# A change to a kernel

A Trainium2 kernel in raw Bass. Each change is traced through the code before it is run; then its result is given, and at the end why.

## The inputs

From the reference program:

~~~python
D_MODEL = 1024
BATCH = 1
SEQ = 512
DEPTH = 2
DEC_BATCH = 8
DEC_SEQ = 1
PAST_LEN = 1024
PAGE_SIZE = 128
N_A_LAYERS = DEPTH // 2
N_B_LAYERS = DEPTH - N_A_LAYERS
A_HEADS = 8
A_DK = D_MODEL // A_HEADS
A_DV = D_MODEL // A_HEADS
CONV_W = 4
CHUNK = 64
A_QKV = 2 * A_HEADS * A_DK + A_HEADS * A_DV
A_IN = A_QKV + A_HEADS * A_DV + 2 * A_HEADS
B_HEADS = 16
B_KV_HEADS = 4
B_HD = D_MODEL // B_HEADS
B_GROUP = B_HEADS // B_KV_HEADS
WINDOW = 128
BLOCK = 128
ROT_DIM = B_HD // 4
ROPE_THETA = 500000.0
D_FF = 2816
N_EXPERTS = 8
TOP_K = 2
D_FF_EXPERT = 1024
N_DENSE = (DEPTH + 1) // 2
N_MOE = DEPTH // 2
EPS = 1e-6
kernel_name = "yoco_gdn_swa_sink_moe_step"
~~~

The reference program's inputs, by name, type and shape:

~~~text
x_prompt: float32 [1, 512, 1024]
x_sample: float32 [8, 1, 1024]
state_conv: float32 [1, 8, 3, 3072]
state_delta: float32 [1, 8, 8, 128, 128]
cache_k_win: float32 [8, 128, 4, 64]
cache_v_win: float32 [8, 128, 4, 64]
a_norm: float32 [1, 1024]
a_w_in: float32 [1, 1024, 4112]
a_conv_w: float32 [1, 4, 3072]
a_A_log: float32 [1, 8]
a_dt_bias: float32 [1, 8]
a_o_norm: float32 [1, 128]
a_w_out: float32 [1, 1024, 1024]
kv_norm: float32 [1024]
w_kv: float32 [1024, 512]
k_norm: float32 [64]
b_norm: float32 [1, 1024]
b_w_q: float32 [1, 1024, 1024]
b_q_norm: float32 [1, 64]
b_sinks: float32 [1, 16]
b_w_o: float32 [1, 1024, 1024]
ffn_norm: float32 [2, 1024]
dense_w_gu: float32 [1, 1024, 5632]
dense_w_down: float32 [1, 2816, 1024]
moe_router: float32 [1, 1024, 8]
moe_router_b: float32 [1, 8]
moe_w_gu: float32 [1, 8, 1024, 2048]
moe_w_down: float32 [1, 8, 1024, 1024]
~~~

## The kernel

This version passes the check below. Parts that the changes do not touch are left out, as marked.

~~~python
from contextlib import ExitStack
import numpy as np
import concourse.bass as bass
from concourse import mybir
F32 = mybir.dt.float32
F32R = mybir.dt.float32r
I32 = mybir.dt.int32
ALU = mybir.AluOpType
ACT = mybir.ActivationFunctionType
AX = mybir.AxisListType.X
ds = bass.ds
D = 1024
# ... lines 13 to 16 left out
AH, DK = 8, 128
NQKV = 3 * AH
C = 128
# ... lines 20 to 127 left out
    c.P = ctx.enter_context(nc.psum_tensor("P", [128, 8, 512], F32))
# ... lines 129 to 138 left out
def load_chunk(c, sp, number, s, src, wait=True):
# ... lines 140 to 160 left out
def three_products(nc, out, w_hi, w_lo, x_hi, x_lo, first, last):
    for n, (w, x) in enumerate(((w_hi, x_hi), (w_hi, x_lo), (w_lo, x_hi))):
        for b in range(2):
            ins = nc.tensor.matmul(out[:, b], w, x[:, b * HALF:(b + 1) * HALF],
                                   start=(first and n == 0), stop=(last and n == 2))
# ... lines 166 to 179 left out
    def start(self, c, sp, wait=True):
# ... lines 181 to 520 left out
        ins = three_products(nc, out, w_hi[:, k], w_lo[:, k], c.x_hi[:, k], c.x_lo[:, k], k == 0, k == KT - 1)
    return ins
LEVELS = (2, 4, 8, 16, 32)
HL = AH // 2
class Lane:
    def __init__(self, c, name, steps):
        self.steps = steps
        self.sems = {who: c.sem(f"{name}_{who}") for who in steps}
        self.at = {who: 0 for who in steps}
    def done(self, ins, who, i, *steps):
        for step in steps:
            assert i * len(self.steps[who]) + self.steps[who].index(step) == self.at[who], (who, i, step)
            self.at[who] += 1
        return ins.then_inc(self.sems[who], len(steps))
    def after(self, eng, i, **steps):
        if 0 <= i < NCH:
            for who, step in steps.items():
                eng.wait_ge(self.sems[who], i * len(self.steps[who]) + self.steps[who].index(step) + 1)
def delta_phase(nc, c, io, L, sp_next, early, split):
    by_level = lambda *names: [f"{name}{s}" for s in LEVELS for name in names]
# ... lines 541 to 548 stand in the diff
                 "pool": ["E1"] + by_level("E")}),
        ("chain", {"pe": ["KS", "U", "S_add", "out", "o_back"],
                   "act": ["sq_o", "root_o"],
                   "dve": ["VS", "v", "v2", "S", "t", "r_o", "ON", "x"],
                   "pool": ["S_dec"]})))
    sem = lambda s: c.sem(f"delta_{s}")
    own, cleared, levelled, stored, last_added = (sem(s) for s in ("own", "cleared", "levelled", "stored", "last_added"))
    edge_turned, edge_read, edge_stored = (sem(f"edge_{s}") for s in ("turned", "read", "stored"))
    (s_loaded, s_decays, s_faded, s_cleared, s_gathered, s_padded, s_turned, s_read, s_masked, s_squared, s_rooted, s_scaled,
     s_scored, s_given, s_outer, s_updated, s_stored) = (c.sem(f"sample_{s}") for s in
        ("loaded", "decays", "faded", "cleared", "gathered", "padded", "turned", "read", "masked", "squared", "rooted", "scaled",
         "scored", "given", "outer", "updated", "stored"))
    L.s_stored, L.stored = s_stored, stored
    gates_pe, gates_dve = sem("gates_pe"), sem("gates_dve")
    ident, ones = cols(c, CI), cols(c, CONE)
    both = (0, 1)
    bank = lambda g, b: c.P[:, 4 * g + b].rearrange("p (h x) -> p h x", h=HL)
    half = lambda g, b, i: c.P[:, 4 * g + b, 256 * i:256 * i + 256].rearrange("p (h x) -> p h x", h=HL)
    heads = lambda g: slice(HL * g, HL * g + HL)
    tokens = lambda part, g, n: L.qkv[:, part * AH + HL * g:part * AH + HL * g + HL, n * C:(n + 1) * C]
    G = lambda g, n: L.G_tok[:, n, heads(g)]
    beta = lambda g, n: L.b_tok[:, n, heads(g)]
    big = lambda name, g, n=0: L.delta[g][name][n % len(L.delta[g][name])]
    small = lambda name, g, n: L.small[g][:, n % 2, L.small_at[name]:L.small_at[name] + HL]
# ... lines 573 to 575 left out
    def per_head(ap, width=C):
        return ap.unsqueeze(2).broadcast_to([ap.shape[0], HL, width])
    def for_heads(ap):
        return ap.unsqueeze(1).broadcast_to([ap.shape[0], HL, ap.shape[1]])
    upper, lower = slice(0, 64), slice(64, 128)
    eye = cols(c, CHALFEYE, 64)
    S = L.s_state
# ... lines 583 to 597 left out
    with nc.Block() as block:
# ... lines 599 to 617 left out
        @block.gpsimd
        def _(pool):
            low = pool.to_reg(NEG)
            nc.gpsimd.memset(s_tok[:], 0.0).then_inc(s_cleared, 1)
            pool.wait_ge(gates_pe, 2)
            for g in both:
                nc.gpsimd.memset(big("F", g), 0.0).then_inc(cleared, 1)
            def mask(g, n):
                prep[g].after(pool, n, dve="diff")
                prep[g].done(nc.gpsimd.affine_select(out=big("AT", g, n), in_=big("AT", g, n), compare_op=ALU.is_ge, fill=low, base=0,
                                                     pattern=[[0, HL], [1, C]], channel_multiplier=-1), "pool", n, "mask")
            def squares(g, n):
                prep[g].after(pool, n - 1, pe="ssq")
                prep[g].done(nc.gpsimd.tensor_tensor(big("SQ", g), tokens(0, g, n), tokens(0, g, n), ALU.mult), "pool", n, "sq_q")
            def scale(g, n):
                prep[g].after(pool, n, dve="c")
                LTc = big("LTc", g)
# ... lines 635 to 648 stand in the diff
                    pool.wait_ge(levelled, 16)
                    inv[g].after(pool, n - 1, pe="Y16")
                elif s == 2:
                    inv[g].after(pool, n - 1, pe="Y32")
                elif s == 4:
                    inv[g].after(pool, n, pe="E1", dve="W1")
                else:
                    inv[g].after(pool, n, pe=f"Y{s // 4}")
                inv[g].done(nc.gpsimd.tensor_tensor(E(g, s), big("LTc", g), for_heads(L.levels[:, s.bit_length() - 1]), ALU.mult),
                            "pool", n, f"E{s}")
            def decay_state(g, n):
                if n == 0:
                    chain[g].done(nc.gpsimd.memset(big("S", g, 1), 0.0), "pool", n, "S_dec")
                else:
                    prep[g].after(pool, n, act="e_last")
                    chain[g].after(pool, n - 1, dve="S", pe="out")
                    chain[g].done(nc.gpsimd.tensor_tensor(big("S", g, n + 1), big("S", g, n), per_head(small("e_last", g, n)), ALU.mult),
# ... lines 666 to 674 left out
                pool.wait_ge(s_scored, 1)
                pool.wait_ge(s_scaled, 4)
                nc.gpsimd.tensor_tensor(d_mask[:, k], prod[:, k].unsqueeze(1).broadcast_to([128, TS, 128]),
                                        cols(c, CPLACE, TS).unsqueeze(2).broadcast_to([128, TS, 128]), ALU.mult).then_inc(s_masked, 1)
            for step in (squares, mask):
                for g in both:
                    step(g, 0)
            for g in both:
                scale(g, 0)
                part(g, 0, 1)
            for g in both:
                part(g, 0, 2)
            for g in both:
                scale_corner(g, 0)
            for n in range(NCH):
                more, last = n + 1 < NCH, n == NCH - 1
                for s in LEVELS:
# ... lines 692 to 698 stand in the diff
                        for g in both:
                            mask(g, n + 1)
                    if s == 8:
                        for g in both:
                            decay_state(g, n)
                    if n == 0 and s == 16:
                        pool.wait_ge(edge_stored, 48)
                        for pad in pads:
                            nc.gpsimd.memset(pad, 0.0).then_inc(s_cleared, 1)
                    if n == 1:
                        fade_sample(LEVELS.index(s))
                    if n == 2 and s < 16:
                        fade_sample(5 + LEVELS.index(s))
                    if last and s in (2, 4):
                        mask_deltas(s // 4)
                if more:
                    for g in both:
                        scale(g, n + 1)
                        part(g, n + 1, 1)
                    for g in both:
# ... lines 719 to 726 stand in the diff
            def turn(to, of):
                for h in range(HL):
                    ins = pe.transpose(to[:, h], of[:, h], ident)
                return ins
            def full(to, lhs, rhs):
                for h in range(HL):
                    ins = pe.matmul(to[:, h], lhs[:, h], rhs[:, h], start=True, stop=True)
                return ins
            def blocks(to, lhs, rhs):
                for h in range(HL):
                    for rows in (upper, lower):
                        ins = pe.matmul(to[rows, h], lhs[rows, h], rhs[rows, h], start=True, stop=True)
                return ins
            def gates_turned():
                for n in range(NCH):
                    ins = pe.transpose(c.P[:, 0, n * 128:(n + 1) * 128], L.gate_rows[:, n * C:(n + 1) * C], ident)
                ins.then_inc(gates_pe, 1)
                pe.matmul(c.P[:, 1, 0:128], ones, L.gate_spread[:], start=True, stop=True).then_inc(gates_pe, 1)
            def gates_summed():
                pe.wait_ge(gates_dve, 2)
                pe.matmul(c.P[:, 2, 0:NCH * AH], cols(c, CU), L.g_tok[:].rearrange("p n h -> p (n h)"),
                          start=True, stop=True).then_inc(gates_pe, 1)
            def decay(g, n):
                prep[g].after(pe, n - 1, dve="bq")
                if n == 0:
                    pe.wait_ge(gates_dve, 4)
                for h in range(HL):
# ... lines 754 to 760 stand in the diff
                prep[g].done(full(bank(g, 3), tokens(1, g, n), tokens(1, g, n)), "pe", n, "kk")
            def query_scores(g, n):
                prep[g].after(pe, n, dve="LT")
                prep[g].done(full(bank(g, 3), tokens(1, g, n), tokens(0, g, n)), "pe", n, "qk")
            def values(g, n):
                prep[g].after(pe, n, dve="attn")
                prep[g].done(turn(bank(g, 3), tokens(2, g, n)), "pe", n, "v_tok")
            def query_sums(g, n):
                prep[g].after(pe, n, dve="VP", pool="sq_q")
                for h in range(HL):
                    ins = pe.matmul(c.P[:, 4 * g + 3, h:h + 1], big("SQ", g)[:, h], ones[:, 0:1], start=True, stop=True)
                prep[g].done(ins, "pe", n, "ssq")
            def first(g, n):
                inv[g].after(pe, n, pool="E1")
                inv[g].after(pe, n - 1, dve="XW32")
                if n == 0:
                    pe.wait_ge(edge_read, 6)
                for h in range(HL):
                    for rows in (upper, lower):
# ... lines 780 to 790 left out
            def join_one(g, n):
                inv[g].after(pe, n, dve="XW32")
                prep[g].after(pe, n, pool="LT12")
                for h in range(HL):
                    ins = pe.matmul(half(g, 0, 0)[lower, h], big("LT12", g, n)[upper, h], X(g)[upper, h], start=True, stop=True)
                inv[g].done(ins, "pe", n, "Y64")
            def join_two(g, n):
                inv[g].after(pe, n, act="Y64")
                for h in range(HL):
                    ins = pe.matmul(half(g, 0, 1)[upper, h], big("Y", g)[lower, h], W(g)[lower, h], start=True, stop=True)
                inv[g].done(ins, "pe", n, "W64")
            def recall(g, n):
                chain[g].after(pe, n - 1, dve="S")
                chain[g].after(pe, n - 1, dve="x")
                prep[g].after(pe, n, pool="k_dec")
                chain[g].done(full(bank(g, 2), tokens(1, g, n), big("S", g, n)), "pe", n, "KS")
            def solve(g, n):
                inv[g].after(pe, n, act="F12")
                prep[g].after(pe, n, dve="VP")
                if n:
                    chain[g].after(pe, n, dve="VS")
                else:
                    pe.wait_ge(s_given, 1)
                ins = full(bank(g, 2), big("F", g), big("VP", g, n))
                if n:
                    chain[g].done(ins, "pe", n, "U")
                else:
                    chain[g].done(ins, "pe", n, "KS", "U")
            def add_state(g, n):
                chain[g].after(pe, n, dve="v2")
                inv[g].after(pe, n + 1, act="Y2")
                ins = full(bank(g, 0), big("KS", g, n), big("WK", g))
                if n < NCH - 1:
                    chain[g].done(ins, "pe", n, "S_add")
                else:
# ... lines 826 to 839 stand in the diff
                    pe.matmul(bank(g, 1)[:, h], tokens(0, g, n)[:, h], big("S", g, n)[:, h], start=(h == 0), stop=False)
            def last_from_chunk(g, n):
                chain[g].after(pe, n, dve="v")
                for h in range(HL):
                    ins = pe.matmul(bank(g, 1)[:, h], big("AT", g, n)[:, h], big("VT", g)[:, h], start=False, stop=(h == HL - 1))
                chain[g].done(ins, "pe", n, "S_add", "out")
            def turn_back(g, n):
                chain[g].after(pe, n, dve="ON")
                chain[g].after(pe, n, dve="v2")
                chain[g].done(turn(bank(g, 2), big("VT", g)), "pe", n, "o_back")
            def edges(part):
                at = (4, 5, 6, 0, 1, 2)[part]
                for m in range(4):
                    ins = pe.transpose(c.P[0:11, at, m * 128:(m + 1) * 128], L.edge[:, part * 4 + m], ident)
                ins.then_inc(edge_turned, 1)
            def sample_rows():
                pe.wait_ge(s_gathered, 3)
# ... lines 857 to 866 left out
            def sample_scores():
                pe.wait_ge(s_padded, 2)
                pe.wait_ge(s_faded, AH)
                prep[0].after(pe, NCH - 1, dve="bq")
# ... lines 871 to 885 left out
            def sample_outer(q):
                k, gp, i = outers[q]
                if q == 0:
                    pe.wait_ge(s_masked, 2)
                    pe.wait_ge(s_given, 2)
                    pe.wait_ge(s_read, 4)
                    prep[1].after(pe, NCH - 1, dve="bq")
                else:
                    pe.wait_ge(s_updated, 2 * q)
                for j in range(2):
                    at = slice(32 * (2 * gp + j), 32 * (2 * gp + j) + 32)
                    ins = pe.matmul(c.P[:, 4 * j + 3].rearrange("p (r v) -> p r v", r=4), k_keep[at, k], d_mask[at, k, 4 * i:4 * i + 4],
                                    start=True, stop=True)
                ins.then_inc(s_outer, 1)
# ... lines 900 to 903 left out
            for g in both:
                decay(g, 0)
            for part in range(3, 6):
                edges(part)
            for step in (keys, key_scores, query_scores, first):
                for g in both:
                    step(g, 0)
            for n in range(NCH):
                more, last = n + 1 < NCH, n == NCH - 1
                for s in LEVELS:
                    for g in both:
                        level_one(g, n, s)
                    if s == 2 and n:
                        for g in both:
                            add_state(g, n - 1)
                        for g in both:
                            if more:
                                decay(g, n + 1)
                    if s == 2 and not n:
                        for g in both:
                            values(g, 0)
                    if s == 4 and n:
                        give_out(1, n - 1)
                    if more and s == 8:
                        for g in both:
                            keys(g, n + 1)
                    if more and s == 16:
                        for g in both:
                            key_scores(g, n + 1)
                    if last and s == 8:
                        sample_back()
                    if last and s >= 16:
                        sample_outer(1 if s == 16 else 3)
# ... lines 937 to 940 left out
                    if s == 2 and not n:
                        for step in (query_sums, lambda g, _: decay(g, 1)):
# ... lines 943 to 945 left out
                    if last and s >= 8:
                        sample_outer({8: 0, 16: 2, 32: 4}[s])
                    if s == 32 and n:
                        for g in both:
                            turn_back(g, n - 1)
                for g in both:
                    join_one(g, n)
                if more:
                    for g in both:
                        query_scores(g, n + 1)
                if n:
                    for g in both:
                        recall(g, n)
                for g in both:
                    join_two(g, n)
                if more:
                    for step in (first, values):
# ... lines 963 to 973 stand in the diff
                if n == NCH - 2:
# ... lines 975 to 984 stand in the diff
        def _(act):
            def copy(to, of, **more):
                return nc.scalar.activation(to, of, ACT.Copy, **more)
            def exp(to, of, ln, n, step):
                ln.done(nc.scalar.activation(to, of, ACT.Exp), "act", n, step)
# ... lines 990 to 998 stand in the diff
                exp(big("AT", g, n), big("AT", g, n), prep[g], n, "e_attn")
            def keys(g, n):
                prep[g].after(act, n, pe="k_tok")
                chain[g].after(act, n - 2, pe="S_add")
                prep[g].done(copy(big("KS", g, n), bank(g, 3)), "act", n, "k_copy")
            def key_sums(g, n):
                prep[g].after(act, n, act="k_copy")
                for h in range(HL):
                    ins = nc.scalar.activation(big("WK", g)[:, h], big("KS", g, n)[:, h], ACT.Square,
                                               accum_out=small("ssk", g, n)[:, h:h + 1])
                prep[g].done(ins, "act", n, "sq_k")
            def key_root(g, n):
                prep[g].after(act, n, act="sq_k")
                prep[g].done(nc.scalar.activation(small("rt", g, n), small("ssk", g, n), ACT.Sqrt, bias=cols(c, CEPS, 1)),
                             "act", n, "root")
            def level(g, n, s):
                inv[g].after(act, n, pe=f"Y{s}")
# ... lines 1016 to 1019 left out
            def corners(g, n):
# ... lines 1021 to 1025 left out
                inv[g].done(copy(F[upper, :, 0:64], W(g)[upper]), "act", n, "F11")
                inv[g].done(copy(F[lower, :, 64:128], W(g)[lower]), "act", n, "F22")
            def corner(g, n):
                inv[g].after(act, n, pe="W64")
                inv[g].done(copy(big("F", g)[upper, :, 64:128], half(g, 0, 1)[upper], scale=-1.0), "act", n, "F12")
            def square_out(g, n):
                chain[g].after(act, n, pe="out")
                if n < NCH - 1:
                    for h in range(HL):
                        ins = nc.scalar.activation(big("VT", g)[:, h], bank(g, 2)[:, h], ACT.Square, accum_out=small("so", g, n)[:, h:h + 1])
# ... lines 1036 to 1038 left out
            def root_out(g, n):
                chain[g].after(act, n, dve="t")
                chain[g].done(nc.scalar.activation(small("so", g, n), small("so", g, n), ACT.Sqrt), "act", n, "root_o")
# ... lines 1042 to 1054 left out
                ins.then_inc(s_squared, 1)
            def sample_roots():
                act.wait_ge(s_squared, 1)
                nc.scalar.activation(L.s_col[:, 0:4], L.s_col[:, 0:4], ACT.Sqrt, bias=cols(c, CEPS, 1)).then_inc(s_rooted, 1)
            def sample_take():
                act.wait_ge(s_scored, 1)
                act.wait_ge(s_scaled, 3)
                copy(q_mem, two(c.P[:, 3, 256:512])).then_inc(s_read, 1)
                prep[1].after(act, NCH - 1, pe="ssq")
                copy(k_keep, k_row).then_inc(s_read, 1)
            def sample_squares():
                act.wait_ge(s_scaled, 5)
                for k in range(2):
                    ins = nc.scalar.activation(junk[:, k], out[:, k], ACT.Square, accum_out=L.s_col[:, 2 * SO + k:2 * SO + k + 1])
                ins.then_inc(s_squared, 1)
                act.wait_ge(s_squared, 2)
                nc.scalar.activation(col(SO), col(SO), ACT.Sqrt, scale=1.0 / DK, bias=cols(c, CEPS, 1)).then_inc(s_rooted, 1)
# ... lines 1072 to 1078 stand in the diff
                more, last = n + 1 < NCH, n == NCH - 1
                for s in LEVELS:
                    for g in both:
                        level(g, n, s)
                    if more and s == 2:
                        for g in both:
                            decays(g, n + 1)
                    if n == 0 and s == 2:
                        nc.scalar.activation(L.s_decay[:], L.gb_sample[:, 0:AH * TS], ACT.Exp).then_inc(s_decays, 1)
                    if s == 4 and n:
                        for g in both:
                            square_out(g, n - 1)
                    if more and s == 8:
                        for step in (keys, mask):
                            for g in both:
                                step(g, n + 1)
                    if more and s == 16:
                        key_sums(0, n + 1)
                    if s == 16 and n:
                        for g in both:
                            root_out(g, n - 1)
                    if more and s == 32:
# ... lines 1101 to 1106 stand in the diff
                        sample_take()
                    if last and s == 4:
                        sample_squares()
                for step in (corners, join, corner):
                    for g in both:
                        step(g, n)
                if n == 0:
                    sample_roots()
            early.high(act, lambda eng: inv[0].after(eng, NCH - 1, act="F22", pe="W64"))
            for step in (square_out, root_out):
                for g in both:
                    step(g, NCH - 1)
            chain[0].after(act, NCH - 1, dve="x")
            chain[1].after(act, NCH - 1, pe="KS")
            split.high(nc, c, act, range(HL))
        @block.vector
        def _(dve):
            own_chain = Chain(dve, own)
            tt = lambda to, a, b, op: nc.vector.tensor_tensor(to, a, b, op)
            def left(g, n):
# ... lines 1127 to 1133 stand in the diff
                prep[g].after(dve, n, act="sq_k")
                cc, c2 = small("c", g, n), small("c2", g, n)
                own_chain.link(nc.vector.tensor_scalar(cc, small("ssk", g, n), EPS, None, ALU.add))
                own_chain.link(nc.vector.reciprocal(cc, cc))
                own_chain.link(tt(cc, cc, beta(g, n), ALU.mult))
                prep[g].done(tt(c2, cc, small("e_left", g, n), ALU.mult), "dve", n, "c")
            def key_scores(g, n):
                prep[g].after(dve, n, pe="kk", act="e_attn")
                inv[g].after(dve, n - 1, pool="E32")
                at, kk, LTc = big("AT", g, n), bank(g, 3), big("LTc", g)
                tt(LTc[upper], kk[upper, :, 0:64], at[upper, :, 0:64], ALU.mult)
                tt(LTc[lower], kk[lower, :, 64:128], at[lower, :, 64:128], ALU.mult)
                prep[g].done(tt(big("LT12", g, n)[upper], kk[upper, :, 64:128], at[upper, :, 64:128], ALU.mult), "dve", n, "LT")
# ... lines 1147 to 1155 stand in the diff
                prep[g].done(tt(big("VP", g, n), bank(g, 3), per_head(small("rt", g, n)), ALU.mult), "dve", n, "VP")
            def query_sums(g, n):
                prep[g].after(dve, n, pe="ssq")
                prep[g].done(nc.vector.tensor_scalar(small("bq", g, n), c.P[:, 4 * g + 3, 0:HL], EPS, EPS * DK, ALU.add, ALU.mult),
                             "dve", n, "bq")
            def first(g, n):
                inv[g].after(dve, n, pool="E1")
                inv[g].after(dve, n - 1, pe="W64", act="F22")
                inv[g].done(tt(W(g), for_heads(eye), E(g, 1), ALU.subtract), "dve", n, "W1")
                inv[g].after(dve, n, pe="E1")
                inv[g].done(tt(X(g), for_heads(eye), half(g, 1, 0), ALU.subtract), "dve", n, "X1")
            def level(g, n, s):
                inv[g].after(dve, n, pe=f"XW{s}")
                XW = big("XW", g).rearrange("p a h x -> p (a h x)")
                inv[g].done(tt(XW, XW, c.P[:, 4 * g + 1], ALU.subtract), "dve", n, f"XW{s}")
            def less_recalled(g, n):
                prep[g].after(dve, n, dve="VP")
                chain[g].after(dve, n, pe="KS")
                VP = big("VP", g, n)
                chain[g].done(tt(VP, VP, bank(g, 2), ALU.subtract), "dve", n, "VS")
            def new_values(g, n):
                chain[g].after(dve, n, pe="U")
                chain[g].after(dve, n - 1, pe="o_back")
                ins = tt(big("VT", g), bank(g, 2), per_head(small("c", g, n)), ALU.mult)
                if n:
                    chain[g].done(ins, "dve", n, "v")
                else:
                    chain[g].done(ins, "dve", n, "VS", "v")
            def state_values(g, n):
                prep[g].after(dve, n + 1, act="sq_k")
                chain[g].done(tt(big("WK", g), bank(g, 2), per_head(small("c2", g, n)), ALU.mult), "dve", n, "v2")
            def add_state(g, n):
# ... lines 1188 to 1195 left out
            def sums_out(g, n):
                so = small("so", g, n)
                chain[g].after(dve, n, act="sq_o")
                prep[g].after(dve, n, dve="bq")
                if n == NCH - 1:
                    own_chain.link(nc.vector.tensor_reduce(so, big("VT", g), AX, ALU.add))
                ins = nc.vector.scalar_tensor_tensor(so, so, 1.0 / DK, small("bq", g, n), ALU.mult, ALU.add)
# ... lines 1203 to 1206 left out
            def norm_out(g, n):
                so = small("so", g, n)
# ... lines 1209 to 1211 left out
                chain[g].done(tt(big("VT", g), bank(g, out_bank(n)), per_head(so), ALU.mult), "dve", n, "ON")
            def gate_out(g, n):
                chain[g].after(dve, n, pe="o_back")
                chain[g].done(nc.vector.scalar_tensor_tensor(tokens(2, g, n), bank(g, 2), c.vec[:, VO:VO + 1],
# ... lines 1216 to 1258 left out
            def sample_update(q):
                k, gp, i = outers[q]
                dve.wait_ge(s_outer, q + 1)
                for j in range(2):
                    p = (4 * k + 2 * gp + j) * TS + 4 * i
                    tt(S[:, p:p + 4], S[:, p:p + 4], c.P[:, 4 * j + 3].rearrange("p (r v) -> p r v", v=128), ALU.add).then_inc(s_updated, 1)
# ... lines 1265 to 1272 left out
            for g in both:
                left(g, 0)
            sample_gather()
            for g in both:
                diff(g, 0)
# ... lines 1278 to 1280 left out
            for step in (key_scores, factors, query_scores, first):
                for g in both:
                    step(g, 0)
            for n in range(NCH):
                more, last = n + 1 < NCH, n == NCH - 1
                for s in LEVELS:
                    if s == 2 and n:
                        for g in both:
                            add_state(g, n - 1)
                        for g in both:
                            if more:
                                left(g, n + 1)
                    if s == 2 and not n:
                        for g in both:
                            values(g, 0)
                    if more and s == 4:
                        for g in both:
                            diff(g, n + 1)
                    if last and s == 8:
                        sample_gate()
                    if s == 16 and n:
                        for g in both:
                            sums_out(g, n - 1)
                    if last and s == 16:
                        sample_update(0)
                        sample_update(1)
                    if last and s == 32:
                        sample_update(3)
# ... lines 1309 to 1319 stand in the diff
                    if last and s == 16:
                        sample_update(2)
                    if s == 16 and n:
                        for g in both:
                            norm_out(g, n - 1)
                    if more and s == 32:
                        for g in both:
                            factors(g, n + 1)
                    if s == 32 and n:
                        for g in both:
                            gate_out(g, n - 1)
                    if n == 0 and s == 8:
                        sample_dots()
                    if n == 1 and s == 2:
                        sample_pads()
                    if n == 1 and s == 8:
                        sample_factors()
                    if last and s == 2:
                        sample_deltas()
                    if last and s == 4:
                        sample_norm()
                    if last and s == 32:
                        sample_update(4)
                if more:
                    for g in both:
                        query_scores(g, n + 1)
                if n:
# ... lines 1347 to 1370 stand in the diff
        self.nc, self.c, self.st = nc, c, st
        self.halves = [slice(i * CHUNK // 2, (i + 1) * CHUNK // 2) for i in range(2)]
        self.hi_half = c.sem("early_hi_half")
    def high(self, act, free):
        nc, c = self.nc, self.c
        free(act)
        act.wait_ge(c.raw_loaded[0], 32 * (self.st.base // 2 + 1))
        for i, part in enumerate(self.halves):
            ins = nc.scalar.activation(c.w_hi[:, 0, part], c.w_raw[:, 0, part], ACT.Copy)
            ins.then_inc((self.hi_half, c.hi_done)[i], 1)
    def low(self, pool, free):
        nc, c = self.nc, self.c
        free(pool)
        for i, part in enumerate(self.halves):
            pool.wait_ge((self.hi_half, c.hi_done)[i], (1, self.st.base + 1)[i])
            ins = nc.gpsimd.tensor_tensor(c.w_lo[:, 0, part], c.w_raw[:, 0, part], c.w_hi[:, 0, part].bitcast(F32), ALU.subtract)
        ins.then_inc(c.lo_done, 1)
# ... lines 1388 to 1471 left out
def dense_phase(nc, c, io, inward, st_gu, st_down, sp_next, L, onward, nxt, sems):
# ... lines 1473 to 1475 left out
    with nc.Block() as block:
# ... lines 1477 to 1493 left out
        def _(pe):
            def gu(i, first):
                for j in range(2):
                    if first and j == 1:
                        inward.sum_up(c, pe, 2)
                        pe.wait_ge(inward.mean_ready, 1)
                    gate_up_tensor(nc, c, pe, st_gu.number(i, j), i * 2 + j, ready, gate_read, up_read, j,
                                   inward if first and j == 0 else None)
            from_first(pe, NFF // 2, gu)
            def down(i, last):
# ... lines 1504 to 1516 left out
        def _(act):
# ... lines 1518 to 1520 left out
            def gu(i, first=False, last=False):
                for j in range(2):
                    if last and j == 1:
# ... lines 1524 to 1526 left out
                    if first and j == 0:
# ... lines 1528 to 1532 left out
            gu(0, first=True)
            with act.Fori(1, NFF // 2 - 1) as i:
                gu(i)
            gu(NFF // 2 - 1, last=True)
# ... lines 1537 to 1550 left out
        def _(dve):
# ... lines 1552 to 1556 left out
            def gu(i, first=False, last=False):
                for j in range(2):
                    if last and j == 1:
# ... lines 1560 to 1562 left out
                    if first and j == 0:
# ... lines 1564 to 1574 left out
            gu(0, first=True)
            with dve.Fori(1, NFF // 2 - 1) as i:
                gu(i)
            gu(NFF // 2 - 1, last=True)
# ... lines 1579 to 1590 left out
class ExpertChunks:
# ... lines 1592 to 1625 left out
    def last(self, kind, e):
        return self.at[kind, e, KT - 1]
AHEAD = 5
def out_and_expert_phase(nc, c, io, L, st, xs, ys):
# ... lines 1630 to 1676 left out
    with nc.Block() as block:
        @block.sync
        def _(sp):
            st.rest(c, sp)
            bound = sp.alloc_register("sp_rounds")
            with sp.Fori(0, bound) as r:
# ... lines 1683 to 1695 left out
                for m in range(w.n):
# ... lines 1697 to 1699 left out
                    for e in range(NE - 2):
                        if m == w.last("down", e) + 9:
# ... lines 1702 to 1751 left out
        def _(pe):
# ... lines 1753 to 1790 left out
            with pe.Fori(0, bound) as r:
                def index(e, bank, at):
                    pe.wait_ge(picked, r * NE + (e + 1))
                    for first, many, col in ((0, BASE, at), (BASE, OVER, at + 1)):
                        for n, rows in blocks:
                            ins = pe.matmul(c.P[0:many, bank, col:col + 1], L.pick[0:rows, e % 2, n, first:first + many],
# ... lines 1797 to 1814 left out
                def products(kind, e, p, bank, over, at, hi, lo, extra):
# ... lines 1816 to 1827 left out
                    def more(used):
# ... lines 1829 to 1836 left out
                    if p % 2 == 0:
                        base(False)
                        yield
                        more(True)
                    else:
                        more(False)
# ... lines 1843 to 1965 left out
        def _(dve):
# ... lines 1967 to 2041 left out
            most, more = m1[:, 0:1], m1[:, 1:2]
            dve.wait_ge(g_diff, 1)
            reduce(most, c.P[:, 6, 64:64 + NE], ALU.max)
            ts(more, most, float(SLOTS), 1.0, ALU.is_gt, ALU.add)
            for r in range(2, ROUNDS):
                if r < ROUNDS - 1:
                    stt(more, most, float(SLOTS * r), more, ALU.is_gt, ALU.add)
                else:
                    nc.vector.scalar_tensor_tensor(L.rounds[:], most, float(SLOTS * r), more, ALU.is_gt, ALU.add)\
                        .then_inc(slots_ready, 1)
            bound = dve.alloc_register("dve_rounds")
            with dve.Fori(0, bound) as r:
# ... lines 2054 to 2068 left out
                def take_index(done, bank, first, many):
                    dve.wait_ge(indexed, r * NE + done)
                    of = c.P[:, bank, 0:2 * many].rearrange("p (e u) -> p e u", u=2)
                    nc.vector.tensor_copy(L.index[:, first:first + many], of[:, :, 0])
                    nc.vector.tensor_copy(L.index[0:OVER, NE + first:NE + first + many], of[0:OVER, :, 1]).then_inc(index_ready, 1)
# ... lines 2074 to 2390 left out
def attend_phase(nc, c, L):
# ... lines 2392 to 2400 left out
    for step, after in (("one3", 13), ("one2", 9), ("one1", 6), ("one0", 3)):
# ... lines 2402 to 2405 left out
    keys = lambda i: 128 * blocks(i)
    bank = lambda x: 2 * (where[x] % 2)
    def scores(i):
        return c.P[:, bank(i):bank(i) + 2].rearrange("p b (g k) -> p (b g) k", g=2)[:, :, 0:keys(i)]
    probs = lambda i: L.probs[:, i % 3, :, 0:keys(i)]
    stat = lambda i, n: L.p_stat[:, i % 3, n]
    RAW, NEGM, SINK, DEN = range(4)
    first = lambda i: 4 * at(i)[1] + 2 * at(i)[2]
    factor = lambda i: L.q_sums[:, first(i):first(i) + 2, 2 * at(i)[0]:2 * at(i)[0] + 2].rearrange("p t g -> p g t")
# ... lines 2415 to 2426 left out
    with nc.Block() as block:
        @block.tensor
        def _(pe):
            def wait_slot(x):
# ... lines 2431 to 2433 left out
                last = turns[n]
                if last not in range(N):
                    pe.wait_ge({"one0": one_copied, "one1": one_scores, "one2": one_copied, "one3": one_out}[last],
                               {"one0": 2, "one1": 2, "one2": 4, "one3": 2}[last])
                else:
                    pe.wait_ge(weighed, last + 1)
            def score(i):
# ... lines 2441 to 2444 left out
                for g in range(2):
                    pe.matmul(scores(i)[:, 2 * g:2 * g + 2], L.ident_r[:], L.mask_r[:, :, 256 - keys(i):256], start=True, stop=False)
                for t in range(2):
                    for g in range(2):
                        ins = pe.matmul(scores(i)[:, 2 * g + t], L.q[half(g), first(i) + t, blk * 128:(blk + 1) * 128],
                                        L.kv[half(g), j, (blk + 1) * 128 - keys(i):(blk + 1) * 128], start=False, stop=t == 1)
# ... lines 2451 to 2461 left out
            def values(i):
# ... lines 2463 to 2515 left out
            for n, x in enumerate(turns):
                issue(n + 2)
                if x in range(N):
                    turn(x)
                    if x:
                        values(x - 1)
            values(N - 1)
# ... lines 2523 to 2646 left out
        def _(pool):
            for i in range(N):
                pool.wait_ge(scaled, i + 1)
                nc.gpsimd.tensor_tensor(probs(i), probs(i), stat(i, DEN).unsqueeze(2).broadcast_to([128, GQ, keys(i)]),
# ... lines 2651 to 2654 left out
def decoder_step(nc, io):
# ... lines 2656 to 2670 left out
    with ExitStack() as whole:
        c = shared_buffers(nc, whole)
        before = nc.snapshot_sems()
# ... lines 2674 to 2677 left out
        nothing = lambda sp: None
        with ExitStack() as layer_a:
# ... lines 2680 to 2717 left out
            with ExitStack() as ctx:
                [L.s_state] = alloc(layer_a, s_state=[128, AH * TS, 128])
                names = ("ssk", "e_left", "e_last", "rt", "c", "c2", "bq", "so")
                L.small_at = {name: HL * i for i, name in enumerate(names)}
                at = c.base["conv_state"]
                L.small = [placed(nc, f"delta_small{g}", [128, 2, HL * len(names)], F32, at + 256 * g) for g in range(2)]
# ... lines 2724 to 2735 left out
                kept = ({"AT": own[2:4], "KS": own[4:6], "VP": own[6:8], "ER": own[8:9], "VT": own[9:10], "WK": own[10:11],
                         "F": own[11:12], "SQ": scratch[0:1]},
                        {"AT": w_hi[4:6], "KS": w_hi[6:8], "VP": w_lo[4:6], "ER": w_lo[6:7], "VT": w_lo[7:8], "WK": scratch[1:2],
                         "F": own[12:13], "SQ": pair[0:1]})
                L.delta = []
                for g, inverse in enumerate((w_hi, w_lo)):
# ... lines 2742 to 2744 left out
                    bufs["LT12"] = halved(inverse[1])
# ... lines 2746 to 2847 left out
~~~

## The check

Each version is built for the chip and then run in the instruction-level simulator with its race detector on. The run must end, and the outputs must be finite and agree with the reference within bounds. A version can fail by a data race, a semaphore race, a deadlock, NaN or inf, wrong values, a read of memory that it has not written, or a refusal by the build. The simulator fills memory that was never written with NaN and refuses most reads of bytes that still belong to an earlier tile.

## Change 1, to the kernel above

~~~diff
--- before.py
+++ after.py
@@ -541,8 +541,8 @@
     prep, inv, chain = ([Lane(c, f"{what}{g}", steps) for g in range(2)] for what, steps in (
         ("prep", {"pe": ["decay", "k_tok", "kk", "qk", "v_tok", "ssq"],
                   "act": ["e_last", "e_left", "e_row", "k_copy", "e_attn", "sq_k", "root"],
-                  "dve": ["left", "diff", "LT", "c", "attn", "VP", "q_dec", "bq"],
-                  "pool": ["sq_q", "mask", "LT", "LT12", "k_dec"]}),
+                  "dve": ["left", "diff", "LT", "c", "attn", "VP", "bq"],
+                  "pool": ["sq_q", "mask", "LT", "LT12", "q_dec", "k_dec"]}),
         ("inv", {"pe": ["E1"] + by_level("Y", "XW") + ["Y64", "W64"],
                  "act": by_level("Y") + ["F11", "F22", "Y64", "F12"],
                  "dve": ["W1", "X1"] + by_level("XW"),
@@ -635,14 +635,17 @@
                 prep[g].done(nc.gpsimd.tensor_tensor(LTc, LTc, per_head(small("c", g, n), 64), ALU.mult), "pool", n, "LT")
             def scale_corner(g, n):
                 LT12 = big("LT12", g, n)
-                ins = nc.gpsimd.tensor_tensor(LT12[upper], LT12[upper], per_head(small("c", g, n)[upper], 64), ALU.mult)
+                prep[g].done(nc.gpsimd.tensor_tensor(LT12[upper], LT12[upper], per_head(small("c", g, n)[upper], 64), ALU.mult),
+                             "pool", n, "LT12")
+            def decay(g, n):
+                prep[g].after(pool, n, pe="qk", act="e_row", pool="sq_q")
+                ins = nc.gpsimd.tensor_tensor(tokens(0, g, n), tokens(0, g, n), big("ER", g), ALU.mult)
                 if n:
-                    prep[g].done(ins, "pool", n, "LT12")
+                    prep[g].done(ins, "pool", n, "q_dec")
+                    ins = nc.gpsimd.tensor_tensor(tokens(1, g, n), tokens(1, g, n), big("ER", g), ALU.mult)
+                    prep[g].done(ins, "pool", n, "k_dec")
                 else:
-                    prep[g].done(ins, "pool", n, "LT12", "k_dec")
-            def decay_keys(g, n):
-                prep[g].after(pool, n, pe="qk", act="e_row")
-                prep[g].done(nc.gpsimd.tensor_tensor(tokens(1, g, n), tokens(1, g, n), big("ER", g), ALU.mult), "pool", n, "k_dec")
+                    prep[g].done(ins, "pool", n, "q_dec", "k_dec")
             def part(g, n, s):
                 if s == 1:
                     prep[g].after(pool, n, pool="LT")
@@ -692,7 +695,10 @@
                     if s < 32:
                         for g in both:
                             part(g, n, 2 * s)
-                    if more and s == 2:
+                    if s == 2:
+                        for g in both:
+                            decay(g, n)
+                    if more and s == 4:
                         for g in both:
                             squares(g, n + 1)
                     if more and s == 4:
@@ -719,8 +725,6 @@
                         part(g, n + 1, 2)
                     for g in both:
                         scale_corner(g, n + 1)
-                    for g in both:
-                        decay_keys(g, n + 1)
             early.low(pool, lambda eng: inv[1].after(eng, NCH - 1, pe="W64", act="F22"))
         @block.tensor
         def _(pe):
@@ -754,7 +758,7 @@
                     ins = pe.transpose(bank(g, 3)[:, h], G(g, n)[:, h:h + 1].broadcast_to([128, 128]), ident)
                 prep[g].done(ins, "pe", n, "decay")
             def keys(g, n):
-                prep[g].after(pe, n, dve="diff")
+                prep[g].after(pe, n, dve="diff", act="e_row")
                 prep[g].done(turn(bank(g, 3), tokens(1, g, n)), "pe", n, "k_tok")
             def key_scores(g, n):
                 prep[g].after(pe, n, act="k_copy")
@@ -826,14 +830,14 @@
                     ins.then_inc(last_added, 1)
             def give_out(g, n):
                 chain[g].after(pe, n, dve="v")
-                prep[g].after(pe, n, dve="q_dec")
+                prep[g].after(pe, n, pool="q_dec")
                 for h in range(HL):
                     if n:
                         pe.matmul(bank(g, 2)[:, h], tokens(0, g, n)[:, h], big("S", g, n)[:, h], start=True, stop=False)
                     ins = pe.matmul(bank(g, 2)[:, h], big("AT", g, n)[:, h], big("VT", g)[:, h], start=(n == 0), stop=True)
                 chain[g].done(ins, "pe", n, "out")
             def last_from_state(g, n):
-                prep[g].after(pe, n, dve="q_dec")
+                prep[g].after(pe, n, pool="q_dec")
                 chain[g].after(pe, n - 1, dve="S")
                 inv[g].after(pe, n, dve="XW32")
                 for h in range(HL):
@@ -963,11 +967,13 @@
                         for g in both:
                             step(g, n + 1)
                 if last:
+                    sample_outer(5)
                     for g in both:
                         last_from_state(g, n)
-                    sample_outer(5)
                 for g in both:
                     solve(g, n)
+                if last:
+                    sample_outer(6)
                 if more:
                     for g in both:
                         query_sums(g, n + 1)
@@ -975,10 +981,9 @@
                     sample_scores()
             for g in both:
                 last_from_chunk(g, NCH - 1)
-            sample_outer(6)
+            sample_outer(7)
             for g in both:
                 add_state(g, NCH - 1)
-            sample_outer(7)
             for g in both:
                 turn_back(g, NCH - 1)
         @block.scalar
@@ -990,9 +995,11 @@
             def decays(g, n):
                 prep[g].after(act, n, dve="left")
                 chain[g].after(act, n - 2, pool="S_dec")
-                prep[g].after(act, n - 1, pool="k_dec")
                 exp(small("e_last", g, n), bank(g, 3)[:, :, C - 1], prep[g], n, "e_last")
                 exp(small("e_left", g, n), small("e_left", g, n), prep[g], n, "e_left")
+            def row_decays(g, n):
+                prep[g].after(act, n, pe="decay")
+                prep[g].after(act, n - 1, pool="k_dec")
                 exp(big("ER", g), bank(g, 3), prep[g], n, "e_row")
             def mask(g, n):
                 prep[g].after(act, n, pool="mask")
@@ -1072,7 +1079,7 @@
             nc.scalar.activation(L.s_col[:, 0:1], cols(c, CEPS, 1), ACT.Exp)
             for part in range(3):
                 edges(part)
-            for step in (decays, keys, mask, key_sums, key_root):
+            for step in (decays, row_decays, keys, mask, key_sums, key_root):
                 for g in both:
                     step(g, 0)
             for n in range(NCH):
@@ -1101,6 +1108,9 @@
                         key_sums(1, n + 1)
                         for g in both:
                             key_root(g, n + 1)
+                    if more and s == 4:
+                        for g in both:
+                            row_decays(g, n + 1)
                     if n == 0 and s == 4:
                         sample_rows()
                     if last and s == 2:
@@ -1127,7 +1137,7 @@
                 prep[g].after(dve, n, pe="decay")
                 prep[g].done(tt(small("e_left", g, n), bank(g, 3)[:, :, C - 1], G(g, n), ALU.subtract), "dve", n, "left")
             def diff(g, n):
-                prep[g].after(dve, n, act="e_row")
+                prep[g].after(dve, n, act="e_left")
                 chain[g].after(dve, n - 2, pe="out")
                 prep[g].done(tt(big("AT", g, n), bank(g, 3), per_head(G(g, n)), ALU.subtract), "dve", n, "diff")
             def factors(g, n):
@@ -1147,9 +1157,6 @@
             def query_scores(g, n):
                 prep[g].after(dve, n, pe="qk")
                 prep[g].done(tt(big("AT", g, n), bank(g, 3), big("AT", g, n), ALU.mult), "dve", n, "attn")
-            def queries(g, n):
-                prep[g].after(dve, n, pool="sq_q")
-                prep[g].done(tt(tokens(0, g, n), tokens(0, g, n), big("ER", g), ALU.mult), "dve", n, "q_dec")
             def values(g, n):
                 prep[g].after(dve, n, pe="v_tok", act="root")
                 chain[g].after(dve, n - 2, pe="U")
@@ -1309,11 +1316,9 @@
                     for g in both:
                         level(g, n, s)
                     if s == 2 and not n:
-                        for step in (queries, query_sums):
+                        for step in (query_sums, lambda g, _: left(g, 1)):
                             for g in both:
                                 step(g, 0)
-                        for g in both:
-                            left(g, 1)
                     if more and s == 16:
                         for g in both:
                             key_scores(g, n + 1)
@@ -1347,24 +1352,26 @@
                     for g in both:
                         less_recalled(g, n)
                 if more:
-                    for step in (first, values, queries):
+                    for step in (first, values):
                         for g in both:
                             step(g, n + 1)
                 if last:
                     sample_update(5)
-                for step in (new_values, state_values):
-                    for g in both:
-                        step(g, n)
+                for g in both:
+                    new_values(g, n)
                 if more:
                     for g in both:
                         query_sums(g, n + 1)
+                for g in both:
+                    state_values(g, n)
+                if last:
+                    sample_update(6)
             for g in both:
                 sums_out(g, NCH - 1)
-            sample_update(6)
-            for step in (norm_out, gate_out, add_state):
+            sample_update(7)
+            for step in (add_state, norm_out, gate_out):
                 for g in both:
                     step(g, NCH - 1)
-            sample_update(7)
             split.low(nc, c, dve, range(1))
 class EarlyWeights:
     def __init__(self, nc, c, st):
~~~

### Trace

1. The diff, hunk by hunk.
- Lanes: `q_dec` leaves prep `dve` (7 steps now) and enters prep `pool` before `k_dec` (6 steps).
- Pool: `decay_keys` becomes `decay`, which scales q and, for n>0, k by `ER`. It moves from the end of trip n-1 to `s == 2` of trip n. `squares` moves from `s == 2` to `s == 4`.
- PE `keys` also waits `e_row`; `give_out` and `last_from_state` wait the pool's `q_dec`.
- PE tail: `sample_outer(5..7)` moves earlier.
- ACT: `e_row` leaves `decays` for `row_decays`, called at start-up and at `s == 4`. The `k_dec` wait goes with it.
- DVE: `diff` waits `e_left` instead of `e_row`. `queries` is gone. `state_values` follows `query_sums`. The tail reorders `sample_update(6)`, `(7)` and `add_state`.

2. Lane order, since `done` asserts it.
- Pool, g, n=0: `squares`, `mask`, `scale` (LT), `scale_corner` (LT12), then `decay` marks `"q_dec", "k_dec"` together. Counts are 1, 2, 3, 4, 6.
- Chunk 1: `squares` and `mask` run at s=4 of trip 0, after `decay(g, 0)` at s=2, giving 7 and 8. `scale` and `scale_corner` give 9 and 10; `decay(g, 1)` at s=2 of trip 1 gives 11 and 12.
- The last trip does `decay` without `more`, so chunk NCH-1 is complete.
- ACT: `decays` at s=2, `row_decays` at s=4 and `keys` at s=8 keep the order e_last, e_left, e_row, k_copy.
- DVE: VP then bq, then the next chunk's left.
Every assertion holds.

3. Can the new waits deadlock?
- `decay(g, n)` waits `qk(n)`, issued by PE at the end of trip n-1; `e_row(n)`, issued by ACT at s=4 of trip n-1; and `sq_q(n)`, from s=4 of trip n-1.
- `row_decays(g, n+1)` waits `k_dec(n)` from pool s=2 of trip n. The pool reaches it after `part(g, n, 4)`, which needs only E1 and W1.
- `squares(n+1)` waits `ssq(n)`. For n=0 PE issues it around s=2, after `VP` and `sq_q(0)`; for later n at the end of the previous trip.
- PE `keys(n+1)` at s=8 waits `diff` and `e_row`, both due at s=4.
No cycle appears in the printed waits.

4. Is `ER`, with one slot per group, overwritten early? `row_decays` carries `prep[g].after(act, n - 1, pool="k_dec")`. That count includes the q step. At n=0 the shared completion of the q multiply supplies it. `ER` is safe.

5. Is q changed while something still reads it? `decay` waits `pe="qk"` and `pool="sq_q"`. For k, `k_tok` and `kk` precede `qk` on PE, whose matmuls complete in program order. `sq_q` is an explicit semaphore wait. The readers `give_out`, `last_from_state` and `recall` wait `q_dec` or `k_dec`. All new pool operands are SBUF, so GpSimd may use them. This is sound.

6. What did the removed `k_dec` wait in `decays` protect besides `ER`? The `e_last` slot n%2 is read by pool `decay_state`, and `chain[g].after(act, n - 2, pool="S_dec")` remains. `e_left` is rewritten by DVE `left` first, behind DVE's own earlier `factors`. Nothing else hung on it.

7. The tail counts.
- `sample_outer(q)` waits `s_updated` 2q.
- `sample_outer(5)` needs 10, from updates 0 to 4, the last at s=32.
- DVE `sample_update(5)` precedes `new_values`. PE issues outer 5, then `solve`, then outer 6, which needs 12: available before DVE blocks on U.
- `sample_update(6)` waits outer 6, which needs no later DVE work.
- Outer 7 needs 14 and sits behind `last_from_chunk`, which needs `v`. Update 7 follows `sums_out`, which needs ACT `square_out` behind that chunk product.
- PE `add_state` precedes `turn_back`, so DVE `add_state` before `norm_out` waits on nothing later, as far as printed. Lines 1188 to 1195 and 1203 to 1206 are left out; `sums_out` precedes `add_state` in both versions.
The tail progresses.

8. PSUM bank 4g+3 within a chunk. PE `decay` writes it. DVE `left` reads it. ACT `e_last` reads it after `left`. Then there are two readers: ACT `exp(big("ER", g), bank(g, 3), ...)` and DVE `tt(big("AT", g, n), bank(g, 3), per_head(G(g, n)), ALU.subtract)`. PE `keys` then overwrites the bank after both, so the write is guarded.

Are the two readers ordered against each other? Formerly `diff` waited `act="e_row"`, so ACT had left the bank. Now `diff` waits `act="e_left"`, the step before `e_row`. `row_decays` waits `pe="decay"` and `k_dec(n-1)`; neither follows `diff(n)`.

9. Could another chain order them?
- Chunk 0: ACT runs `decays(0)`, `decays(1)`, `row_decays(0)`, `row_decays(1)`. DVE runs `left(0)`, `left(1)`, `sample_gather()`, `diff(0)`, `diff(1)`. At n=0 the `k_dec` wait is skipped by `0 <= i`. `diff(1, 0)` needs prep[1] ACT count 2, and `e_row` makes it 3. After count 2, ACT may read bank 7 for `e_row` while DVE reads bank 7 for `diff`: 128 partitions and 512 columns each.
- Middle chunk n+1: DVE issues `diff` at s=4 before its level 4. ACT issues `row_decays` at s=4 after `level(g, n, 4)`, which waits `Y4`. PE `Y4` needs the XW results of level 2, and DVE issues those before the s=4 `diff`. So `Y4` does not imply `diff` has finished, and the reads remain unordered.
- No chunk n = NCH exists after the last trip, so the pair occurs for chunks 0 to NCH-1.

10. Are two reads a fault? They leave the values unchanged in a plain memory model. The Trainium skill's PSUM page, however, says that two engines on one bank and quadrant collide, ScalarE reads against VectorE reads included, with wrong data for the readers. So this is a PSUM bank conflict that no wait prevents. Whether the detector reports reads against reads is not stated on the printed lines.

11. Other moved reads. `state_values` reads bank 4g+2 after `query_sums`. PE's next writes to that bank, `give_out` and `turn_back`, lie behind the `v2` wait of `add_state` or of `turn_back` itself. `query_sums` reads bank 4g+3, and `decay(n+1)` waits `bq`. `sample_outer` writes banks 3 and 7 only after `s_read` and `bq`. These close.

12. Weighing. Lane order, counts, `ER` reuse and the sample tail hold. The one open place is ACT `e_row` beside DVE `diff` on bank 4g+3, left without order by the new `act="e_left"`. The overlap is likely already at chunk 0. The forecast is a bank conflict, with the doubt that a checker may ignore paired reads, in which case the version would pass.

Verdict before the run: it fails with a data race (chance of passing: 45 in 100).

### Result

The version failed with a data race.

~~~text
PsumBankConflict: PSUM bank conflict (core 0): Activation READ(P) and the earlier DVE READ(P) both use PSUM bank 3, partitions 0-31, and nothing orders them: the earlier instruction is DVE instruction #192 and engine Activation is only synchronized with DVE instructions through #188.
Prior Instruction I-5326 : DVE TensorTensor wait:S[prep0_act]>=2 out=[dt.float32@delta_own_set+1024:[[6656, 128], [1, 512]]] in=[dt.float32@P_set+1536:[[4096, 128], [1, 512]], dt.float32@G_tok_set:[[32, 128], [1, 4], [0, 128]]] op=AluOpType.subtract  update:S[prep0_dve]++1
Current Instruction I-4947 : ACT Activation wait:S[prep0_pe]>=1 out=[dt.float32@delta_own_set+4096:[[6656, 128], [1, 512]]] in=[dt.float32@P_set+1536:[[4096, 128], [1, 512]], 0, 1, 0] func=ActivationFunctionType.Exp  update:S[prep0_act]++1
~~~

## Trying a fix

Step 8 of the trace found this fault and step 9 its chunk 0 form: the earlier DVE READ(P) is `diff` behind prep0_act>=2, and the Activation READ(P) is `e_row` behind prep0_pe>=1, both on bank 3. Activation's knowledge of DVE ends at #188, before #192. Having `row_decays` wait for `diff` keeps the early `diff`.

~~~diff
--- before.py
+++ after.py
@@ -999,5 +999,5 @@
                 exp(small("e_left", g, n), small("e_left", g, n), prep[g], n, "e_left")
             def row_decays(g, n):
-                prep[g].after(act, n, pe="decay")
+                prep[g].after(act, n, pe="decay", dve="diff")
                 prep[g].after(act, n - 1, pool="k_dec")
                 exp(big("ER", g), bank(g, 3), prep[g], n, "e_row")
~~~

For both groups and every chunk the `e_row` read of bank 4g+3 now follows the completed `diff`, which itself needs only `e_left` and an older `out`. Lane counts stay. `diff` stands before DVE level 4 and needs nothing behind `row_decays`, so no printed cycle arises; `sample_gather` and `sample_pads` are left out, a small deadlock risk. A second conflict from the moved tail or the dropped `k_dec` wait may have been hidden. Passing is more likely than not. Chance of passing: 82 in 100.

The patched version passed the check.

The run confirms that ordering `e_row` behind `diff` removes the conflict and that neither the feared deadlock nor a hidden second conflict appears in the check; the patched version was not run on a chip. The patch cures the fault. It gives up only the freedom of the Exp to start before `diff` ends. The kept `pe="decay"` is already implied through `left`, `e_left` and `diff`. The old `act="e_row"` wait in `diff` would order the pair too.

## Why change 1 failed

In the kernel before the change, `prep[g].after(dve, n, act="e_row")` ordered the pair, with ACT first. The deciding rule is the check's, and the Trainium skill's PSUM page agrees: ScalarE and VectorE reads of one bank and quadrant at the same time collide, raise `PSUM_COLLISION` and mostly return wrong data. On a chip the two reads could return wrong data whenever they overlap (not run).

The trace in hindsight. The forecast was right. Steps 8 and 9 decided it, and they hold. Step 9 illustrated the fault with group 1 and bank 7; the message names the same code for group 0. The result settles the doubt in step 10: the detector does report two reads. Step 7 admits unseen lines. Step 9's middle-chunk argument leans on PE's `level_one`, and step 11's on the place of `give_out(0, ...)`; neither is printed. The message says nothing of the middle chunks. The patched version passes, which agrees with the lane order and the progress of the tail found in steps 2 and 7.

To carry over. When a change moves or weakens a wait between two engines that read one PSUM bank and quadrant, check that something still orders the two reads, since ScalarE and VectorE reads there at the same time collide, even though neither writes.
